# A change to a kernel

A Trainium2 kernel in raw Bass. Each change is traced through the code before it is run; then its result is given, and at the end why.

## The inputs

From the reference program:

~~~python
D_MODEL = 2048
BATCH = 1
SEQ = 256
DEPTH = 1
GRID_W = 64
CTX_LEN = 256
EPS = 1e-6
N_MOD = 6
D_MIX = D_MODEL
D_FOURIER = D_MIX // 2
N_FOURIER_GROUPS = 4
FOURIER_GROUP = D_FOURIER // N_FOURIER_GROUPS
D_SSM = D_MIX - D_FOURIER
SSM_HEAD_DIM = 64
SSM_HEADS = D_SSM // SSM_HEAD_DIM
SSM_GROUPS = 2
SSM_STATE = 128
SSM_CONV = 3
SSM_CHUNK = 128
D_BC = SSM_GROUPS * SSM_STATE
D_XBC = D_SSM + 2 * D_BC
OFF_Z = D_FOURIER
OFF_XBC = OFF_Z + D_SSM
OFF_DT = OFF_XBC + D_XBC
D_IN_PROJ = OFF_DT + 2 * SSM_HEADS
PEER_HEADS = 8
PEER_TOPK = 16
PEER_N_KEYS = 128
PEER_EXPERTS = PEER_N_KEYS * PEER_N_KEYS
PEER_KEY_DIM = 128
PEER_HALF = PEER_KEY_DIM // 2
PEER_TOKEN_BLOCK = 128
kernel_name = 'fourier_ssd_peer_hybrid_dit'
~~~

The reference program's inputs, by name, type and shape:

~~~text
x: float32 [1, 256, 2048]
c: float32 [1, 2048]
ctx: float32 [1, 256, 2048]
c_ctx: float32 [2048]
w_mod: float32 [1, 2048, 12288]
b_mod: float32 [1, 12288]
g_pre_mix: float32 [1, 2048]
g_post_mix: float32 [1, 2048]
g_pre_ffn: float32 [1, 2048]
g_post_ffn: float32 [1, 2048]
w_in: float32 [1, 2048, 3616]
w_fmix: float32 [1, 4, 256, 256]
conv_w: float32 [1, 3, 1536]
conv_b: float32 [1, 1536]
dt_bias_f: float32 [1, 16]
dt_bias_b: float32 [1, 16]
a_log_f: float32 [1, 16]
a_log_b: float32 [1, 16]
d_skip_f: float32 [1, 16]
d_skip_b: float32 [1, 16]
ssm_norm_w: float32 [1, 1024]
w_out: float32 [1, 2048, 2048]
w_query: float32 [1, 2048, 1024]
sub_keys_1: float32 [1, 8, 128, 64]
sub_keys_2: float32 [1, 8, 128, 64]
expert_u: float32 [1, 16384, 2048]
expert_v: float32 [1, 16384, 2048]
~~~

## The kernel

This version passes the check below. Parts that the changes do not touch are left out, as marked.

~~~python
from contextlib import ExitStack
import concourse.bass as bass
from concourse import mybir
F32 = mybir.dt.float32
U32 = mybir.dt.uint32
ALU = mybir.AluOpType
ACT = mybir.ActivationFunctionType
AX = mybir.AxisListType
P = 128
D = 2048
KT = D // P
NQ = 512
EPS = 1e-6
HEADS, HD = 16, 64
OFF_XBC, OFF_DT = 2048, 3584
XBLK, BBLK, NBLK = 8, 10, 12
GROUPS = 4
NF = 129
PH = 8
TOPK = 16
NKEYS = 128
UNITS = 2 * PH
GR = 4
NU = 8
EARLY = 5
U_EARLY = 20
BUF = 4
PARTS = 4
HALF = D // 2
BLK = PH * TOPK
DENSE = UNITS - 2
N_DENSE = DENSE * TOPK
SLOTS = [BLK, N_DENSE - BLK]
BATCH = 4
BATCHES = P // BATCH
V_SLOTS = 4
TILES = 4
LAST_TILES = 3
# ... lines 39 to 46 stand in the diff
N_RING = 4
ROWS = [m for kind, i in ITEMS for m in {"u": [], "pair": [i, i + 1], "full": [i]}[kind]]
GAIN_AT = 200
TAILS, MORE_TAILS = 4, 8
MASKED = -1e30
LOWEST = -3.0e38
C_C, C_CTX, C_BMOD, C_GPM, C_GQM, C_GPF, C_GQF, C_CW, C_CB, C_NW = 0, 16, 32, 128, 144, 160, 176, 192, 228, 240
NCOL = 248
K_ID, K_ONE, K_TU, K_TL, K_MF, K_MB = range(6)
NCST = 6
KIB = 256
RING = ([("in", OFF_XBC + n * NQ) for n in range(3)]
        + [("in", n * NQ) for n in range(4)]
        + [("out", n * NQ) for n in range(4)]
        + [("query", n * NQ) for n in range(2)])
R_XBC, R_FZ, R_OUT, R_QUERY = 0, 3, 7, 11
CHUNKS = 8
SET_OF = [0, 1, 2, 0, 1, 2, 1, 2]
SET_USE = [SET_OF[:c + 1].count(SET_OF[c]) for c in range(CHUNKS)]
SET_FREE = [0, 0, 0, 1, 2, 3, 5, 6]
AHEAD = 4
PIECES = 4
DT_AT = AHEAD + 1
MID_QUOTA = [3, 1, 4, 9, 9, 2, 4]
LATE_QUOTA = [4, 1, 1, 4, 1, 21]
LATE = 5
ROOT_G, ROOT_Y, ROOT_X, ROOT_F = 4, 6, 7, 10
OUT_ORDER = [(0, 0), (0, 1), (1, 0), (1, 1), (2, 0), (3, 0), (2, 1), (3, 1)]
TAIL_QUOTA = [0, 1, 3, 5, 8, 8, 8, 7, 7, 7, 6, 4]
ROWS_AT = (2, 0)
SUMS_AT = {(1, 0): 6, (1, 1): 7}
H2T_AT = 4
EXP_AT = 3
KEYS_AFTER, PAIRS_AFTER = 1, 5
FIRST_KEYS_AFTER, FIRST_PAIRS_AFTER, FIRST_WEIGHTS_AFTER = 4, 9, 3
WEIGHTS_AFTER = 15
STATES = [(2, 0), (3, 0), (3, 1), (2, 1), (0, 0), (1, 1)]
def xbc_bank(b):
    return b if b < AHEAD else 6 if b == AHEAD else b % 2
def ring_count(k):
    return 16 * U_EARLY // EARLY + sum(32 if kind == "pair" else 16 for kind, _ in ITEMS[k % N_RING:k + 1:N_RING])
def build(nc, x, ctx_in, w_mod, w_in, w_fmix, w_out, w_query, k1t, k2t, expert_u, expert_v,
          cols_in, rows_in, cst_in, dft_in, iota_in, out):
    with ExitStack() as ctx:
        arena = ctx.enter_context(nc.sbuf_tensor("arena", [P, 207 * KIB], F32))
        PS = ctx.enter_context(nc.psum_tensor("PS", [P, 8, NQ], F32))
        def sem(name):
            return ctx.enter_context(nc.semaphore(name))
# ... lines 95 to 141 left out
        oh1, oh2 = [[at(160 + 4 * a + 2 * b, BATCH * P).rearrange("p (t i) -> p t i", t=BATCH) for b in range(2)] for a in range(2)]
        eT, coefT = at(180.5, 2 * P).rearrange("p (a t) -> p a t", a=2), at(181.5, P)
# ... lines 144 to 170 left out
        used = [0]
        def small(n, space=misc, dtype=F32):
            a = used[0]
            used[0] += n
            assert used[0] <= 896
# ... lines 176 to 191 left out
        iota128 = small(P)
# ... lines 193 to 205 left out
        def per_head(v, d, t):
            return dth(v)[:, d, t, :].unsqueeze(2).to_broadcast([P, HEADS, HD])
        def heads(a):
            return a.rearrange("p (h c) -> p h c", h=HEADS)
        small_in = sem("small_in")
        row_in = [sem(f"row_in{t}") for t in range(4)]
        mid_in, late_in = sem("mid_in"), sem("late_in")
        keys_in = sem("keys_in")
        ring_in = [sem(f"ring_in{s}") for s in range(2)]
        piece_in = [sem(f"piece_in{i}") for i in range(PIECES)]
        chunk_in = [sem(f"chunk_in{i}") for i in range(3)]
        tail_in = [sem(f"tail_in{s}") for s in range(MORE_TAILS)]
        act_order, dve_order, pool_order = sem("act_order"), sem("dve_order"), sem("pool_order")
        s2_ready, ssq_ready, var_ready, std_ready = sem("s2_ready"), sem("ssq_ready"), sem("var_ready"), sem("std_ready")
        xn_ready, xt_ps, ht_evac, ht_copied = sem("xn_ready"), sem("xt_ps"), sem("ht_evac"), sem("ht_copied")
        mod_ps, modrow_evac, modT_ps, ht_mod = sem("mod_ps"), sem("modrow_evac"), sem("modT_ps"), sem("ht_mod")
        mod_read = sem("mod_read")
        pads, s2pad_ready = sem("pads"), sem("s2pad_ready")
        shf_ready, betapart_ready = sem("shf_ready"), sem("betapart_ready")
        ht_shift, beta_ps, beta_ready = sem("ht_shift"), sem("beta_ps"), sem("beta_ready")
        xbc_ps, convin_evac, convmid_ready, cv_ready = sem("xbc_ps"), sem("convin_evac"), sem("convmid_ready"), sem("cv_ready")
        tr_ps, row_evac = sem("tr_ps"), sem("row_evac")
        tail_used, col_ps = sem("tail_used"), sem("col_ps")
        dt_ps, exp_in, ln_ready, adt_ready, cum_ps = sem("dt_ps"), sem("exp_in"), sem("ln_ready"), sem("adt_ready"), sem("cum_ps")
        cum_ready, dec_ready, wst_ready = sem("cum_ready"), sem("dec_ready"), sem("wst_ready")
        h_ps, h_evac, gt_ps, gt_evac = sem("h_ps"), sem("h_evac"), sem("gt_ps"), sem("gt_evac")
        decay_in = [sem(f"decay_in{d}") for d in range(2)]
        d_ready, e_ready, m_ready = sem("d_ready"), sem("e_ready"), sem("m_ready")
        w_ready, st_ps, st_used, y_ps, y_used, y_init = sem("w_ready"), sem("st_ps"), sem("st_used"), sem("y_ps"), sem("y_used"), sem("y_init")
        o_ps, o_used = sem("o_ps"), sem("o_used")
        pq_ps, pq_evac = sem("pq_ps"), sem("pq_evac")
        at_ps, at_evac, yf_ps, odd_evac, yf_evac = [sem(n) for n in (
            "at_ps", "at_evac", "yf_ps", "odd_evac", "yf_evac")]
        yg_ready, gsq_ready, yn_ready, yt_ps, yt_evac = [sem(n) for n in (
            "yg_ready", "gsq_ready", "yn_ready", "yt_ps", "yt_evac")]
        wo_ps, wo_evac = sem("wo_ps"), sem("wo_evac")
        vec_ready, rows_ps, rows_evac = sem("vec_ready"), sem("rows_ps"), sem("rows_evac")
        dram_out, grow_in = sem("dram_out"), sem("grow_in")
        x1_ready, h2_ready = [sem(n) for n in (
            "x1_ready", "h2_ready")]
        h2T_ps, h2T_evac, q_ps, q_evac, keys_zero, sc_ps, sc_evac = [sem(n) for n in (
            "h2T_ps", "h2T_evac", "q_ps", "q_evac", "keys_zero", "sc_ps", "sc_evac")]
        u_in = [sem(f"u_in{s}") for s in range(NU)]
        v_in = [sem(f"v_in{s}") for s in range(V_SLOTS)]
# ... lines 250 to 257 stand in the diff
        nmax_ready, eexp_ready, idx_ready, gate_ready = sem("nmax_ready"), sem("eexp_ready"), sem("idx_ready"), sem("gate_ready")
        u_used, v_used, coef_ready = sem("u_used"), sem("v_used"), sem("coef_ready")
        gelu_ready, coef_done, route_step = [sem(n) for n in (
            "gelu_ready", "coef_done", "route_step")]
        tailc_ready, dtpart_ready = sem("tailc_ready"), sem("dtpart_ready")
        fsq_ready, out_ready, out_done = [sem(n) for n in (
            "fsq_ready", "out_ready", "out_done")]
        block = ctx.enter_context(nc.Block())
        def chain(eng, order):
            count = [0]
            def step(ins):
                count[0] += 1
                ins.then_inc(order, 1)
                eng.wait_ge(order, count[0])
            return step
        N_SMALL = 4
        @block.sync
        def _(sp):
            wide = {"in": w_in, "out": w_out, "query": w_query}
            def ring_load(j):
                i = j - 2
                if i >= R_OUT:
                    sp.wait_ge(wo_ps, OUT_ORDER.index((i - R_OUT, 1)) + 1)
                elif i >= R_FZ:
                    sp.wait_ge(h_ps, 2 * (i - R_FZ + 1))
                elif i == R_XBC:
                    sp.wait_ge(beta_ps, 1)
                elif i > R_XBC:
                    sp.wait_ge(xbc_ps, 4 * (i - R_XBC + 1))
                elif j == R_XBC + 1:
                    sp.wait_ge(mod_ps, 4)
                name, c0 = RING[j]
                src = wide[name].rearrange("(k p) n -> p k n", p=P)[:, :, c0:c0 + NQ]
                for i in range(PIECES):
                    part = slice(i * KT // PIECES, (i + 1) * KT // PIECES)
                    sp.dma_start(wring[j % 2][:, part], src[:, part]).then_inc(ring_in[j % 2], 16)
            def first_piece(i):
                part = slice(i * KT // PIECES, (i + 1) * KT // PIECES)
                src = w_in.rearrange("(k p) n -> p k n", p=P)[:, part, OFF_XBC:OFF_XBC + NQ]
                sp.dma_start(wring[R_XBC][:, part], src).then_inc(piece_in[i], 16)
            def chunk_load(c):
# ... lines 299 to 307 left out
            for dst, src in ((cols, cols_in), (cst[:, 0:K_TU], cst_in[:, 0:K_TU]), (rowv, rows_in.to_broadcast([P, 128])), (fixed, iota_in)):
                sp.dma_start(dst, src).then_inc(small_in, 16)
# ... lines 310 to 324 left out
            def decay_load(i):
                c, d = divmod(i, 2)
                r0 = 64 * d + HEADS * c
                src = cum_dram[r0:r0 + HEADS, :].rearrange("h l -> (h l)").unsqueeze(0).to_broadcast([P, HEADS * P])
# ... lines 329 to 333 left out
            def grow_load(v):
                src = rows_dram[KT * v:KT * v + KT, :].rearrange("k p -> (k p)").unsqueeze(0).to_broadcast([P, D])
# ... lines 336 to 376 left out
            def tile_load(i):
                if i == 0:
                    sp.wait_ge(u_used, U_EARLY)
                elif i == 2:
                    sp.wait_ge(idx_ready, UNITS)
                elif i == 3:
                    sp.wait_ge(g_ps, 2 * BATCHES)
# ... lines 384 to 395 left out
            for i in range(2 * PARTS):
                t, q = divmod(i, PARTS)
                part = slice(q * D // PARTS, (q + 1) * D // PARTS)
# ... lines 399 to 402 left out
        def _(pool):
# ... lines 404 to 438 left out
            for c in range(2):
                nc.gpsimd.tensor_tensor(heads(yssm[c]), heads(xs[:, c, :]),
                                        skip[0].unsqueeze(2).to_broadcast([P, HEADS, HD]), ALU.mult).then_inc(y_init, 1)
# ... lines 442 to 472 left out
            def gather_u(n):
                if n % TOPK == 0:
                    pool.wait_ge(idx_ready, n // TOPK + 1)
                if n < U_EARLY:
                    if n == EARLY - 1:
                        pool.wait_ge(h2_ready, 2)
                    if n >= EARLY:
                        pool.wait_ge(u_used, n - EARLY + 1)
                    gather(expert_u, early[n % EARLY], early_in[n % EARLY], n)
                    return
                if n == U_EARLY:
                    pool.wait_ge(q_ps, UNITS)
                if n >= U_EARLY + NU:
                    pool.wait_ge(u_used, n - NU + 1)
                s = (n - U_EARLY) % NU
                gather(expert_u, uslot[s], u_in[s], n)
            def gather_v(m):
                if m == 0:
                    pool.wait_ge(dram_out, 80)
                if m >= V_SLOTS:
                    pool.wait_ge(v_used, m - V_SLOTS + 1)
                gather(expert_half, vslot[m % V_SLOTS], v_in[m % V_SLOTS], m, idx_left)
            def item_load(k):
                kind, i = ITEMS[k]
                slot, arrived = bring[k % N_RING], early_in[k % N_RING]
                if k == 0:
                    pool.wait_ge(sc_ps, UNITS)
                elif k in (1, 2):
                    pool.wait_ge(v_used, V_PE)
                elif k == 3:
                    pool.wait_ge(idx_ready, UNITS)
                if k >= N_RING:
                    before, j = ITEMS[k - N_RING]
                    if before == "u":
                        pool.wait_ge(u_used, j + 1)
                    else:
                        pool.wait_ge(row_added, ROWS.index(j + 1 if before == "pair" else j) + 1)
                if kind == "u" and i % TOPK == 0:
                    pool.wait_ge(idx_ready, i // TOPK + 1)
                if kind == "pair":
                    gather(expert_half, slot[:, 0:HALF], arrived, i, idx_left)
# ... lines 514 to 540 stand in the diff
                item_load(k)
        @block.scalar
        def _(act):
            step = chain(act, act_order)
            A = nc.scalar.activation
            act.wait_ge(small_in, 16 * N_SMALL)
            A(s2[:, :, 0], cols[:, C_C:C_C + KT], ACT.Silu).then_inc(s2_ready, 1)
            A(s2[:, :, 1], cols[:, C_CTX:C_CTX + KT], ACT.Silu).then_inc(s2_ready, 1)
            for t in range(4):
                act.wait_ge(row_in[t], 16)
                if t:
                    act.wait_ge(ssq_ready, t)
                A(square_out, (xrow + ctxrow)[t], ACT.Square, accum_out=ssq[:, t:t + 1]).then_inc(ssq_ready, 1)
                act.wait_ge(var_ready, t + 1)
                A(rstd[:, t:t + 1], rstd[:, t:t + 1], ACT.Sqrt).then_inc(std_ready, 1)
            def hT_out(t):
                for q in range(4):
                    act.wait_ge(xt_ps, 4 * t + q + 1)
                    A(hT[:, t // 2, 4 * q:4 * q + 4, (t % 2) * P:(t % 2 + 1) * P],
                      PS[:, 4 + q, :].rearrange("p (k t) -> p k t", k=4), ACT.Copy).then_inc(ht_evac, 1)
            def modrow_out(c):
                act.wait_ge(mod_ps, c + 1)
                if c >= 2:
                    act.wait_ge(modT_ps, c - 1)
                A(modrow[c % 2], PS[:, 4, :], ACT.Copy).then_inc(modrow_evac, 1)
            hT_out(1)
            hT_out(3)
            for c in range(CHUNKS):
                modrow_out(c)
            act.wait_ge(beta_ps, 1)
            A(betapart, PS[:, 4, :], ACT.Copy).then_inc(betapart_ready, 1)
            act.wait_ge(pads, 8)
            def conv_in(b):
                act.wait_ge(xbc_ps, b + 1)
                if b >= 2:
                    act.wait_ge(convmid_ready, b - 1)
                ns = 2 if b < BBLK else 1
                if b < AHEAD:
                    act.wait_ge(beta_ready, 1)
                    for s in range(2):
                        ins = A(convin[b % 2][:, s, 1:257], PS[:, xbc_bank(b), 256 * s:256 * s + 256], ACT.Identity, bias=beta[:, b, s:s + 1])
# ... lines 582 to 595 left out
            def rows_out(b):
                act.wait_ge(tr_ps, b + 1)
                src = PS[:, 2 + b % 2, :].rearrange("p (t c) -> p t c", t=4)
                dst = xs[:, :, b * P:(b + 1) * P] if b < XBLK else brow[:, :, b - XBLK, :]
                A(dst, src, ACT.Copy).then_inc(row_evac, 1)
# ... lines 601 to 625 left out
            def fz_out(j):
# ... lines 627 to 630 left out
                dst = (frow if j < 4 else zrow)[t][:, c * NQ:(c + 1) * NQ]
                A(dst, PS[:, j % 2, :], ACT.Copy if j < 4 else ACT.Silu).then_inc(h_evac, 1)
# ... lines 633 to 692 left out
            def wo_out(n, t):
                act.wait_ge(wo_ps, OUT_ORDER.index((n, t)) + 1)
                ps = PS[:, (n % 2) * 2 + t, :]
                dst = yrow[t][:, n * NQ:(n + 1) * NQ]
                step(A(dst, ps, ACT.Square, accum_out=ysq[:, 4 * t + n:4 * t + n + 1]))
                A(dst, ps, ACT.Copy).then_inc(wo_evac, 1)
# ... lines 699 to 721 left out
            def scores_out(u):
                act.wait_ge(sc_ps, u + 1)
# ... lines 724 to 731 left out
            for u in range(UNITS):
                t, h = divmod(u, PH)
# ... lines 734 to 743 left out
            scores_out(UNITS - 1)
            softmax_exp(1)
            def slots_out(blk):
                act.wait_ge(slots_ps, 2 * blk + 1)
                if blk:
                    act.wait_ge(oh1_ready, BATCHES)
                used = slice(0, SLOTS[blk])
                A(eT[used, 0, :], PS[used, 2, 0:P], ACT.Copy)
                A(eT[used, 1, :], PS[used, 2, P:2 * P], ACT.Copy, scale=1.0 if blk else -1.0).then_inc(slots_evac, 1)
            def coef_out(blk):
                act.wait_ge(slots_ps, 2 * blk + 2)
                A(coefT[0:SLOTS[blk], :], PS[0:SLOTS[blk], 3, 0:P], ACT.Copy).then_inc(slots_evac, 1)
            def second_halves(b):
                act.wait_ge(slots_evac, 2)
                if b >= 2:
                    act.wait_ge(g_ps, b - 1)
                o = oh2[b % 2]
                for i in range(BATCH):
                    ins = A(o[:, i, :], iota128, ACT.Abs, bias=eT[:, 1, b * BATCH + i:b * BATCH + i + 1])
                step(ins)
                step(A(o, o, ACT.Relu, scale=-1.0, bias=1.0))
                for i in range(BATCH):
                    ins = A(o[:, i, :], o[:, i, :], ACT.Copy, scale=coefT[:, b * BATCH + i:b * BATCH + i + 1])
                ins.then_inc(oh2_ready, 1)
            def g_out(b):
                blk, t = divmod(b * BATCH, P)
                act.wait_ge(g_ps, b + 1)
                A(G[blk][:, :, t:t + BATCH], PS[:, 6 + b % 2, :].rearrange("p (t i) -> p i t", t=BATCH), ACT.Copy).then_inc(g_evac, 1)
            def diagonal(m):
                if m >= DIAGS:
                    act.wait_ge(v_used, m - DIAGS + 1)
                A(diag_slot[m % DIAGS], ident, ACT.Copy, scale=coef[:, m:m + 1]).then_inc(coef_ready, 1)
            def unit(u):
                p = u % BUF
                for g in range(TOPK // GR):
                    act.wait_ge(u_used, u * TOPK + GR * (g + 1))
                    if g == 0:
                        act.wait_ge(gate_ready, u + 1)
                    A(gelu[:, p, GR * g:GR * g + GR], dots[:, p, GR * g:GR * g + GR], ACT.Gelu).then_inc(gelu_ready, 1)
                    act.wait_ge(gelu_ready, u * (TOPK // GR) + g + 1)
                    for j in range(GR * g, GR * g + GR):
                        n = u * TOPK + j
                        A(coef[:, n:n + 1], gelu[:, p, j:j + 1], ACT.Copy, scale=gate[:, p, j:j + 1]).then_inc(coef_done, 1)
                    act.wait_ge(coef_done, u * TOPK + GR * (g + 1))
                    if g == 0 and 1 <= u < UNITS - 1:
                        softmax_exp(u + 1)
                    first = u * TOPK + GR * g
                    for n in range(first, first + GR):
                        for m in V_AT.get(n + 6, []):
                            diagonal(m)
                    for n in range(first, first + GR):
                        if n == T_AT:
                            slots_out(0)
# ... lines 797 to 806 stand in the diff
            for m in V_LATE[1]:
                diagonal(m)
            for b in range(BATCHES):
                g_out(BATCHES + b)
                for m in V_LATE.get(b + 2, []) if b else []:
                    diagonal(m)
            for u in range(DENSE, UNITS):
                unit(u)
            def square(b, src, col):
                A(squares[b], src, ACT.Square, accum_out=fsq[:, col:col + 1]).then_inc(fsq_ready, 1)
            def last_root(blk):
                act.wait_ge(var_ready, ROOT_F + blk + 1)
                A(fss[:, blk:blk + 1], fss[:, blk:blk + 1], ACT.Sqrt).then_inc(std_ready, 1)
            act.wait_ge(row_added, BLK - V_PE)
            act.wait_ge(tile_used, NKEYS // 2)
            square(0, acc[0], 0)
            A(warm, ident[:, 0:1], ACT.Sqrt)
            act.wait_ge(row_added, len(ROWS))
            act.wait_ge(tile_used, NKEYS - LAST_TILES)
            square(1, acc[1][:, 0:HALF], 4)
            act.wait_ge(blk_done, 1)
            square(2, PS[:, 2:4, :].rearrange("p b n -> p (b n)"), 1)
            last_root(0)
            for h in range(2):
                act.wait_ge(right_added, h + 1)
                part = slice(HALF + h * NQ, HALF + (h + 1) * NQ)
                A(squares[3][:, h * NQ:(h + 1) * NQ], acc[1][:, part], ACT.Square, accum_out=fsq[:, 5 + h:6 + h]).then_inc(fsq_ready, 1)
            last_root(1)
        @block.vector
        def _(dve):
            step = chain(dve, dve_order)
            V = nc.vector
            tt, stt, ts = V.tensor_tensor, V.scalar_tensor_tensor, V.tensor_scalar
            step(V.memset(s2pad, 0.0))
            step(V.memset(tails[:, 2 * KT:4 * KT], 0.0))
            dve.wait_ge(s2_ready, 2)
            V.tensor_copy(s2pad[:, :, 0:2], s2).then_inc(s2pad_ready, 1)
            def normalise(t):
                r = rstd[:, t:t + 1]
                dve.wait_ge(ssq_ready, t + 1)
                ts(r, ssq[:, t:t + 1], 1.0 / D, EPS, ALU.mult, ALU.add).then_inc(var_ready, 1)
# ... lines 848 to 851 left out
                ts(xn[t % 2], (xrow + ctxrow)[t], r, None, ALU.mult).then_inc(xn_ready, 1)
# ... lines 853 to 866 left out
            def mod_columns(c):
                ks = slice(4 * (c % 4), 4 * (c % 4) + 4)
# ... lines 869 to 871 left out
                tt((modc if c < 4 else shf)[:, ks], got, cols[:, b0:b0 + 4].unsqueeze(2).to_broadcast([P, 4, 2]),
                   ALU.add).then_inc(mod_read, 1)
                dve.wait_ge(mod_read, c + 1)
            for c in range(4):
                mod_columns(c)
                ks = slice(4 * c, 4 * c + 4)
                gain = cols[:, C_GPM + 4 * c:C_GPM + 4 * c + 4].unsqueeze(2).to_broadcast([P, 4, 2])
                step(stt(scl[:, ks], modc[:, ks], 1.0, gain, ALU.add, ALU.mult))
                for k in range(4 * c, 4 * c + 4):
                    for s in range(2):
                        ts(hT[:, s, k, :], hT[:, s, k, :], scl[:, k, s:s + 1], None, ALU.mult).then_inc(ht_mod, 1)
# ... lines 883 to 885 left out
            def tail_tiles(n0, n1):
                for n in range(n0, n1):
                    half, k = divmod(n, KT)
# ... lines 889 to 895 left out
                    if k == 0:
                        if half in (2, 3):
                            dve.wait_ge(col_ps, half - 1)
                        ins = ts(acc, tile, s2[:, k, 0:1], None, ALU.mult)
# ... lines 900 to 903 left out
            def conv(b):
# ... lines 905 to 910 left out
                step(ts(mid, src[:, 0:ns, 1:257], w[1], cols[:, C_CB + b:C_CB + b + 1], ALU.mult, ALU.add))
# ... lines 912 to 915 left out
            for k in range(KT):
                for s in range(2):
                    ts(hT[:, s, k, :], hT[:, s, k, :], shf[:, k, s:s + 1], None, ALU.add).then_inc(ht_shift, 1)
# ... lines 919 to 921 left out
            for b in range(NBLK):
                conv(b)
                if b == DT_AT + 1:
                    dve.wait_ge(dt_ps, 2)
                    bias = rowv[:, 0:32].rearrange("p (d h) -> p d h", d=2).unsqueeze(2).to_broadcast([P, 2, 4, HEADS])
                    step(V.tensor_copy(dth(dt_raw), PS[:, 6, 0:128].rearrange("p (t d h) -> p d t h", t=4, d=2)))
                    for d in range(2):
                        step(tt(dth(dt_raw)[:, d], dth(dt_raw)[:, d], rowv[:, 16 * d:16 * d + 16].unsqueeze(1).to_broadcast([P, 4, HEADS]), ALU.add))
# ... lines 930 to 932 left out
                    for d in range(2):
                        ea = rowv[:, 32 + 16 * d:48 + 16 * d].unsqueeze(1).to_broadcast([P, 4, HEADS])
                        stt(dth(adt)[:, d], dth(dt)[:, d], -1.0, ea, ALU.mult, ALU.mult).then_inc(adt_ready, 1)
                if b == DT_AT + 3:
                    dve.wait_ge(cum_ready, 1)
                    ts(iota128, PS[:, 6, 256:384], -1.0, None, ALU.add)
                    tt(wst, PS[:, 6, 128:256], cum, ALU.subtract).then_inc(exp_in, 1)
                    dve.wait_ge(dec_ready, 3)
                    tt(wst, wst, dt, ALU.mult).then_inc(wst_ready, 1)
# ... lines 942 to 944 left out
            def d_make(i):
                c, d = divmod(i, 2)
                dve.wait_ge(decay_in[d], 16 * (c + 1))
                cm = dth(cum)[:, d, c, :].unsqueeze(2).to_broadcast([P, HEADS, P])
                mask = cst[:, K_MF + d, :].unsqueeze(1).to_broadcast([P, HEADS, P])
                step(tt(h3(E[d]), h3(E[d]), cm, ALU.subtract))
                stt(h3(E[d]), h3(E[d]), 0.0, mask, ALU.min, ALU.add).then_inc(d_ready, 1)
            def m_make(i):
                c, d = divmod(i, 2)
# ... lines 954 to 956 left out
                for g in range(2):
                    gt = GT[:, g, c, :].unsqueeze(1).to_broadcast([P, 8, P])
                    tt(e4[:, g], e4[:, g], gt, ALU.mult).then_inc(m_ready, 1)
# ... lines 960 to 963 left out
            def st_decay(n, new, old):
                t, d = STATES[n]
                step(tt(heads(new), heads(old), per_head(dec, d, t), ALU.mult))
            def st_update(n, new, old):
# ... lines 968 to 971 left out
                tt(n2, n2, PS[:, 6:8, :], ALU.add).then_inc(st_used, 1)
                dve.wait_ge(st_used, n + 1)
            def y_add(c):
# ... lines 975 to 977 left out
                tt(y2, y2, PS[:, 6:8, :], ALU.add).then_inc(y_used, 1)
                dve.wait_ge(y_used, c + 1)
            def o_add(i):
                c, d = divmod(i, 2)
                dve.wait_ge(o_ps, i + 1)
                tt(heads(R[:, 0:1024]), PS[:, 6:8, :].rearrange("p b (h c) -> p (b h) c", c=HD),
# ... lines 984 to 987 left out
                step(tt(yssm[c], yssm[c], R[:, 0:1024], ALU.add))
            def yf_add(g):
                dve.wait_ge(odd_evac, g + 1)
                even = PS[:, 4, 0:2 * NF].rearrange("p (b n) -> p b n", b=2)
                step(tt(catF[:, 2 * g:2 * g + 2, 0:NF], even, odd, ALU.add))
                tt(catF[:, 2 * g:2 * g + 2, 255:P:-1], even[:, :, 1:P], odd[:, :, 1:P], ALU.subtract).then_inc(yf_evac, 1)
            def y_gate(c):
                dve.wait_ge(h_evac, 8)
                tt(yssm[c], yssm[c], zrow[c], ALU.mult).then_inc(yg_ready, 1)
# ... lines 997 to 1001 left out
                ts(rs, gsq[:, 2 * c:2 * c + 2], 1.0 / NQ, EPS, ALU.mult, ALU.add).then_inc(var_ready, 1)
                dve.wait_ge(std_ready, ROOT_G + c + 1)
                step(V.reciprocal(rs, rs))
                for g in range(2):
                    yg = yssm[c][:, g * NQ:(g + 1) * NQ]
                    ts(yg, yg, rs[:, g:g + 1], None, ALU.mult).then_inc(yn_ready, 1)
            dve.wait_ge(mid_in, 32)
            dve.wait_ge(col_ps, 4)
            tt(tailc[:, 0:2, :], PS[:, 7, 256:288].rearrange("p (v k) -> p v k", v=2),
# ... lines 1011 to 1013 left out
            tt(g1, g1, cols[:, C_GQM:C_GQM + KT], ALU.mult).then_inc(vec_ready, 1)
# ... lines 1015 to 1050 left out
            def yt_out(c):
                dve.wait_ge(yt_ps, c + 1)
                nw = cols[:, C_NW:C_NW + 8].unsqueeze(2).to_broadcast([P, 8, P])
                src = PS[:, 6 - 4 * c:8 - 4 * c, :].rearrange("p b (k t) -> p (b k) t", t=P)
                tt(catS[:, :, c * P:(c + 1) * P], src, nw, ALU.mult).then_inc(yt_evac, 1)
# ... lines 1056 to 1059 left out
            step(tt(c1, PS[:, 5, 272:288], cols[:, C_BMOD + 64:C_BMOD + 80], ALU.add))
# ... lines 1061 to 1063 left out
            step(tt(gf, PS[:, 4, 16:32], cols[:, C_BMOD + 80:C_BMOD + 96], ALU.add))
            tt(gf, gf, cols[:, C_GQF:C_GQF + KT], ALU.mult).then_inc(vec_ready, 1)
            for t in range(2):
                dve.wait_ge(row_in[t], 32)
            def x1_make(t):
# ... lines 1069 to 1071 left out
                ts(r, r, 1.0 / D, EPS, ALU.mult, ALU.add).then_inc(var_ready, 1)
# ... lines 1073 to 1076 left out
                tt(xrow[t], xrow[t], yrow[t], ALU.add).then_inc(x1_ready, 1)
            def x1_variance(t):
                dve.wait_ge(ssq_ready, 4 + t + 1)
                ts(xsq[:, t:t + 1], xsq[:, t:t + 1], 1.0 / D, EPS, ALU.mult, ALU.add).then_inc(var_ready, 1)
            def h2_make(t):
# ... lines 1082 to 1087 left out
                tt(h2row[t], h2row[t], Grow[1], ALU.add).then_inc(h2_ready, 1)
# ... lines 1089 to 1099 left out
            def pick_keys(u):
                dve.wait_ge(sc_evac, u + 1 if u <= 1 else UNITS)
# ... lines 1102 to 1106 left out
                go(tt(c3, v12[:, 0, :].unsqueeze(2).to_broadcast([P, TOPK, TOPK]),
                      v12[:, 1, :].unsqueeze(1).to_broadcast([P, TOPK, TOPK]), ALU.add))
            def pick_pairs(u):
                p, top = u % 2, tops[u % 2]
                top16(top, pos, cand, cand_cut)
                ts(nmax[:, p:p + 1], top[:, 0:1], -1.0, None, ALU.mult).then_inc(nmax_ready, 1)
                go(ts(posh[:, 0, :], pos, 4, None, ALU.logical_shift_right))
                go(ts(posh[:, 1, :], pos, TOPK - 1, None, ALU.bitwise_and))
                for a in range(2):
                    go(tt(onehot, posh[:, a, :].unsqueeze(2).to_broadcast([P, TOPK, TOPK]),
                          iota16.unsqueeze(1).to_broadcast([P, TOPK, TOPK]), ALU.is_equal))
                    go(tt(onehot, onehot, i12f[:, a, :].unsqueeze(1).to_broadcast([P, TOPK, TOPK]), ALU.mult))
                    go(V.tensor_reduce(e_all[a][:, u * TOPK:(u + 1) * TOPK], onehot, AX.X, ALU.add))
                e1, e2 = [e[:, u * TOPK:(u + 1) * TOPK] for e in e_all]
                at_u = slice(u * TOPK, (u + 1) * TOPK)
                if u < DENSE:
                    go(stt(idx[:, at_u], e1, float(NKEYS), e2, ALU.mult, ALU.add))
                    ts(idx_left[:, at_u], idx[:, at_u], 1, None, ALU.logical_shift_left).then_inc(idx_ready, 1)
                else:
                    stt(idx[:, at_u], e1, float(NKEYS), e2, ALU.mult, ALU.add).then_inc(idx_ready, 1)
            def weights(u):
                p = u % 2
                dve.wait_ge(eexp_ready, u + 1)
                go(V.reciprocal(esum[:, p:p + 1], esum[:, p:p + 1]))
                ts(gate[:, u % BUF, :], eexp[p], esum[:, p:p + 1], None, ALU.mult).then_inc(gate_ready, 1)
                dve.wait_ge(gate_ready, u + 1)
            def dot(n):
                u, j = divmod(n, TOPK)
                if n < U_EARLY:
                    rows = early[n % EARLY]
                    dve.wait_ge(early_in[n % EARLY], 16 * (n // EARLY + 1))
                elif n >= N_DENSE:
                    k = ITEMS.index(("u", n))
                    rows = bring[k % N_RING]
                    dve.wait_ge(early_in[k % N_RING], ring_count(k))
                else:
                    s = (n - U_EARLY) % NU
                    rows = uslot[s]
                    dve.wait_ge(u_in[s], 16 * ((n - U_EARLY) // NU + 1))
                V.tensor_tensor_reduce(out=rows, in0=rows, in1=h2row[u // PH], scale=1.0,
                                       scalar=0.0, op0=ALU.mult, op1=ALU.add,
                                       accum_out=dots[:, u % BUF, j:j + 1]).then_inc(u_used, 1)
# ... lines 1149 to 1164 stand in the diff
                if m == V_PE:
                    dve.wait_ge(v_used, V_PE)
                    ins = stt(a, row, c, PS[:, 0:2, :].rearrange("p b n -> p (b n)"), ALU.mult, ALU.add)
                elif m == BLK:
                    dve.wait_ge(g_ps, 2 * BATCHES)
                    ins = ts(a[:, 0:HALF], row, c, None, ALU.mult)
                elif m < N_DENSE:
                    ins = stt(a[:, 0:HALF], row, c, a[:, 0:HALF], ALU.mult, ALU.add)
                elif m == N_DENSE:
                    ts(a[:, HALF:D], row[:, HALF:D], c, None, ALU.mult)
                    ins = stt(a[:, 0:HALF], row[:, 0:HALF], c, a[:, 0:HALF], ALU.mult, ALU.add)
                else:
                    ins = stt(a, row, c, a, ALU.mult, ALU.add)
                ins.then_inc(row_added, 1)
                dve.wait_ge(row_added, ROWS.index(m) + 1)
            def item(k):
                kind, i = ITEMS[k]
                if kind == "u":
                    dot(i)
                    return
                row = bring[k % N_RING]
                dve.wait_ge(coef_done, i + 2 if kind == "pair" else i + 1)
                dve.wait_ge(early_in[k % N_RING], ring_count(k))
                if kind == "full":
                    add_row(i, row)
                else:
                    add_row(i, row[:, 0:HALF])
                    add_row(i + 1, row[:, HALF:D])
            def close(blk):
                f = fss[:, blk:blk + 1]
                dve.wait_ge(fsq_ready, {0: 3, 1: 5}[blk])
                n = {0: 2, 1: 3}[blk]
                step(V.tensor_reduce(f, fsq[:, 4 * blk:4 * blk + n], AX.X, ALU.add))
                ts(f, f, 1.0 / D, EPS, ALU.mult, ALU.add).then_inc(var_ready, 1)
                if blk:
                    for h in range(2):
                        part = slice(HALF + h * NQ, HALF + (h + 1) * NQ)
                        tt(grown[1][:, part], acc[1][:, part], Grow[3][:, part], ALU.mult)
                else:
                    tt(grown[0][:, HALF:D], PS[:, 2:4, :].rearrange("p b n -> p (b n)"), Grow[3][:, HALF:D], ALU.mult)
                dve.wait_ge(std_ready, ROOT_F + blk + 1)
                step(V.reciprocal(f, f))
                for q in range(PARTS):
                    part = slice(q * D // PARTS, (q + 1) * D // PARTS)
                    src = acc[0][:, part] if blk == 0 and q < PARTS // 2 else grown[blk][:, part]
                    stt(x1row[blk][:, part], src, f, x1row[blk][:, part], ALU.mult, ALU.add).then_inc(out_ready, 1)
            pick_keys(0)
            x1_variance(1)
            pick_pairs(0)
            h2_make(1)
            for n in range(N_DENSE):
                dot(n)
                if n in weights_after:
                    weights(weights_after[n])
                if n in keys_after:
# ... lines 1220 to 1226 stand in the diff
            for k in range(len(ITEMS)):
                item(k)
                if ITEMS[k] == ("u", N_DENSE + TOPK - 1):
                    weights(UNITS - 1)
                if ITEMS[k] == ("pair", GAIN_AT):
                    dve.wait_ge(fsq_ready, 1)
                    dve.wait_ge(grow_in, 96)
                    step(tt(acc[0], acc[0], Grow[3][:, 0:HALF], ALU.mult))
            dve.wait_ge(tile_used, NKEYS - LAST_TILES)
            tt(grown[1][:, 0:HALF], acc[1][:, 0:HALF], Grow[3][:, 0:HALF], ALU.mult)
            dve.wait_ge(blk_done, 1)
            close(0)
            for h in range(2):
                part = slice(HALF + h * NQ, HALF + (h + 1) * NQ)
                dve.wait_ge(blk_done, 2 + h)
                tt(acc[1][:, part], acc[1][:, part], PS[:, 4 + h, :], ALU.add).then_inc(right_added, 1)
            dve.wait_ge(right_added, 2)
            close(1)
        @block.tensor
        def _(pe):
            M = nc.tensor.matmul
            def ring_wait(j):
                n = len([i for i in range(j % 2, j + 1, 2) if i != R_XBC])
                pe.wait_ge(ring_in[j % 2], 16 * PIECES * n)
            def row_transposes(t):
                pe.wait_ge(xn_ready, t + 1)
                for q in range(4):
                    if t >= 2:
                        pe.wait_ge(ht_copied if t == 2 else ht_evac, q + 1)
                    for i in range(4):
                        k = 4 * q + i
                        ins = nc.tensor.transpose(PS[:, 4 * (t % 2) + q, i * P:(i + 1) * P], xn[t % 2][:, k * P:(k + 1) * P], ident)
                    ins.then_inc(xt_ps, 1)
            def mod_product(c):
                g = SET_OF[c]
                pe.wait_ge(chunk_in[g], 16 * PIECES * SET_USE[c])
                pe.wait_ge(modrow_evac, c) if c else pe.wait_ge(ht_evac, 8)
                for i in range(4):
                    for j in range(4):
                        ins = M(PS[32 * j:32 * j + 32, 4, :], s2pad[:, 4 * i + j, :], chunk_set[g][i][:, j, :],
                                start=(i == 0), stop=(i == 3), tile_position=(0, 32 * j))
# ... lines 1268 to 1289 left out
            def xbc(b):
# ... lines 1291 to 1297 left out
                dst = PS[:, xbc_bank(b), 0:256 * ns]
                for k in range(KT):
# ... lines 1300 to 1302 left out
                    o = dst.rearrange("p (s t) -> p s t", s=2) if ns == 2 else dst
# ... lines 1304 to 1385 left out
            def half_chunk(j):
                c, t = divmod(j, 2)
# ... lines 1388 to 1414 left out
            def y_state(i):
                c, d = divmod(i, 2)
# ... lines 1417 to 1549 left out
            def query(u):
                t, h = divmod(u, PH)
# ... lines 1552 to 1561 left out
            def key_scores(u):
                t, h = divmod(u, PH)
# ... lines 1564 to 1568 left out
                M(PS[:, 6 + u % 2, 0:256], qT[:, h, t * P:(t + 1) * P], keys[:, h, :], start=True, stop=True).then_inc(sc_ps, 1)
            h2_transposes(0)
            for u in range(UNITS):
# ... lines 1572 to 1578 left out
            key_scores(UNITS - 1)
# ... lines 1580 to 1585 left out
            def slot_transposes(blk):
                pe.wait_ge(idx_ready, (PH, DENSE)[blk])
                if blk:
                    pe.wait_ge(slots_evac, 2)
                part = slice(blk * BLK, blk * BLK + SLOTS[blk])
                nc.tensor.transpose(PS[0:SLOTS[blk], 2, 0:P], e_all[0][:, part], ident)
                nc.tensor.transpose(PS[0:SLOTS[blk], 2, P:2 * P], e_all[1][:, part], ident).then_inc(slots_ps, 1)
            def coef_transpose(blk):
                pe.wait_ge(coef_done, blk * BLK + SLOTS[blk])
                nc.tensor.transpose(PS[0:SLOTS[blk], 3, 0:P], coef[:, blk * BLK:blk * BLK + SLOTS[blk]], ident).then_inc(slots_ps, 1)
            def scatter(b):
                pe.wait_ge(oh1_ready, b + 1)
                pe.wait_ge(oh2_ready, b + 1)
                pe.wait_ge(g_evac, b - 1) if b >= 2 else pe.wait_ge(sc_evac, UNITS)
                used = slice(0, SLOTS[b // BATCHES])
                for i in range(BATCH):
                    ins = M(PS[:, 6 + b % 2, i * P:(i + 1) * P], oh1[b % 2][used, i, :], oh2[b % 2][used, i, :], start=True, stop=True)
                ins.then_inc(g_ps, 1)
            def all_experts(i, blk):
                for h in range(2):
                    ins = M(PS[:, 2 + 2 * blk + h, :], G[blk][:, i, :], tile[i % TILES][:, h * NQ:(h + 1) * NQ], start=(i == 0), stop=(i == NKEYS - 1))
                    if i == NKEYS - 1 and blk + h:
                        ins.then_inc(blk_done, 1)
                return ins
            for n in range(N_DENSE):
                if n == T_AT:
                    slot_transposes(0)
                    coef_transpose(0)
                if n == T_MORE:
# ... lines 1615 to 1617 left out
                if n in G_AT:
                    scatter(G_AT[n])
            coef_transpose(1)
            for b in range(BATCHES):
                scatter(BATCHES + b)
                for m in V_LATE.get(b, []):
                    expert_rows(m)
            pe.wait_ge(g_evac, 2 * BATCHES)
# ... lines 1626 to 1629 left out
            for blk in range(2):
                for i in range(NKEYS - LAST_TILES, NKEYS):
                    pe.wait_ge(tile_in[i % TILES], 16 * (i // TILES + 1))
                    all_experts(i, blk)
# ... lines 1634 to 1672 left out
~~~

## The check

Each version is built for the chip and then run in the instruction-level simulator with its race detector on. The run must end, and the outputs must be finite and agree with the reference within bounds. A version can fail by a data race, a semaphore race, a deadlock, NaN or inf, wrong values, a read of memory that it has not written, or a refusal by the build. The simulator fills memory that was never written with NaN and refuses most reads of bytes that still belong to an earlier tile.

## Change 1, to the kernel above

~~~diff
--- before.py
+++ after.py
@@ -39,8 +39,8 @@
 DIAGS = 5
 V_SPREAD, V_PE = 86, 96
 V_AT = {n: [m for m in range(V_SPREAD) if 28 + 9 * m // 4 == n] for n in range(N_DENSE)}
-G_AT = {146 + 2 * b: b for b in range(BATCHES)}
-T_AT, T_MORE = 140, 214
+H_AT, G_AT, OUT_AT = [{n + 2 * b: b for b in range(BATCHES)} for n in (146, 152, 154)]
+T_AT, T_MORE = 140, 218
 V_LATE = {1: [86, 87, 88, 89], 5: [90], 9: [91], 13: [92], 17: [93], 21: [94], 25: [95]}
 ITEMS = [x for i in range(2 * TOPK) for x in (("u", N_DENSE + i), ("pair", V_PE + 2 * i))]
 ITEMS += [x for i in range(2 * TOPK) for x in (("pair", V_PE + 4 * TOPK + 2 * i), ("full", N_DENSE + i))]
@@ -250,8 +250,8 @@
         blk_done = sem("blk_done")
         right_added = sem("right_added")
         tile_in = [sem(f"tile_in{s}") for s in range(TILES)]
-        slots_ps, slots_evac, oh1_ready, oh2_ready = [sem(n) for n in (
-            "slots_ps", "slots_evac", "oh1_ready", "oh2_ready")]
+        slots_ps, slots_evac, oh1_ready, oh2_raw, oh2_ready = [sem(n) for n in (
+            "slots_ps", "slots_evac", "oh1_ready", "oh2_raw", "oh2_ready")]
         g_ps, g_evac, tile_used, row_added = [sem(n) for n in (
             "g_ps", "g_evac", "tile_used", "row_added")]
         early_in = [sem(f"early_in{s}") for s in range(EARLY)]
@@ -514,27 +514,23 @@
                     gather(expert_half, slot[:, HALF:D], arrived, i + 1, idx_left)
                 else:
                     gather(expert_u if kind == "u" else expert_v, slot, arrived, i)
-            def first_halves(b):
-                blk, t = divmod(b * BATCH, P)
-                pool.wait_ge(slots_evac, {0: 1, 1: 3}[blk])
-                if b == 0:
-                    pool.wait_ge(sc_ps, UNITS)
-                if b >= 2:
-                    pool.wait_ge(g_ps, b - 1)
-                used = slice(0, SLOTS[blk])
-                for i in range(BATCH):
-                    ins = nc.gpsimd.tensor_scalar(oh1[b % 2][used, i, :], iota128[used], eT[used, 0, t + i:t + i + 1], None, ALU.is_equal)
-                ins.then_inc(oh1_ready, 1)
+            def weigh_halves(b):
+                t = b * BATCH - P
+                used = slice(0, SLOTS[1])
+                if b == BATCHES:
+                    pool.wait_ge(slots_evac, 4)
+                pool.wait_ge(oh2_raw, b - BATCHES + 1)
+                nc.gpsimd.tensor_tensor(oh2[b % 2][used], oh2[b % 2][used],
+                                        coefT[used, t:t + BATCH].unsqueeze(2).to_broadcast([SLOTS[1], BATCH, P]),
+                                        ALU.mult).then_inc(oh2_ready, 1)
             pool.wait_ge(col_ps, 8)
             for n in range(N_DENSE):
                 gather_u(n)
                 for m in V_AT[n]:
                     gather_v(m)
-                if n in G_AT:
-                    first_halves(G_AT[n])
             item_load(0)
             for b in range(BATCHES):
-                first_halves(BATCHES + b)
+                weigh_halves(BATCHES + b)
                 for m in V_LATE.get(b, []):
                     gather_v(m)
             for k in range(1, len(ITEMS)):
@@ -797,10 +793,10 @@
                             coef_out(0)
                         if n == T_MORE:
                             slots_out(1)
-                        if n + 4 in G_AT:
-                            second_halves(G_AT[n + 4])
-                        if n in G_AT:
-                            g_out(G_AT[n])
+                        if n in H_AT:
+                            second_halves(H_AT[n])
+                        if n in OUT_AT:
+                            g_out(OUT_AT[n])
             for u in range(DENSE):
                 unit(u)
             coef_out(1)
@@ -1149,16 +1145,20 @@
             keys_after = {FIRST_KEYS_AFTER: 1} | {TOPK * (r - 1) + KEYS_AFTER: r for r in range(2, UNITS)}
             pairs_after = {FIRST_PAIRS_AFTER: 1} | {TOPK * (r - 1) + PAIRS_AFTER: r for r in range(2, UNITS)}
             weights_after = {FIRST_WEIGHTS_AFTER: 0} | {TOPK * (r - 1) + WEIGHTS_AFTER: r for r in range(1, UNITS)}
+            def one_hot(dst, a, b):
+                blk, t = divmod(b * BATCH, P)
+                n = SLOTS[blk]
+                return tt(dst[b % 2][0:n], iota128[0:n].unsqueeze(1).to_broadcast([n, BATCH, P]),
+                          eT[0:n, a, t:t + BATCH].unsqueeze(2).to_broadcast([n, BATCH, P]), ALU.is_equal)
+            def first_halves(b):
+                dve.wait_ge(slots_evac, 1 if b < BATCHES else 3)
+                if b == 0:
+                    dve.wait_ge(sc_ps, UNITS)
+                if b >= 2:
+                    dve.wait_ge(g_ps, b - 1)
+                one_hot(oh1, 0, b).then_inc(oh1_ready, 1)
             def second_halves(b):
-                t = b * BATCH - P
-                used = slice(0, SLOTS[1])
-                if b == BATCHES:
-                    dve.wait_ge(slots_evac, 4)
-                dve.wait_ge(g_ps, b - 1)
-                for i in range(BATCH):
-                    ins = ts(oh2[b % 2][used, i, :], iota128[used], eT[used, 1, t + i:t + i + 1], coefT[used, t + i:t + i + 1],
-                             ALU.is_equal, ALU.mult)
-                ins.then_inc(oh2_ready, 1)
+                one_hot(oh2, 1, b).then_inc(oh2_raw, 1)
             def add_row(m, row):
                 a = acc[m // BLK]
                 c = coef[:, m:m + 1]
@@ -1220,7 +1220,10 @@
                     pick_keys(keys_after[n])
                 if n in pairs_after:
                     pick_pairs(pairs_after[n])
+                if n in G_AT:
+                    first_halves(G_AT[n])
             for b in range(BATCHES, 2 * BATCHES):
+                first_halves(b)
                 second_halves(b)
             pick_keys(UNITS - 1)
             pick_pairs(UNITS - 1)
~~~

### Trace

1. Hunks in diff order.
- Constants: `H_AT`, `G_AT`, `OUT_AT` start at 146, 152 and 154 with step 2; `T_MORE` goes from 214 to 218.
- Semaphores: `oh2_raw` is new.
- Pool: `first_halves` (writes `oh1`) goes; `weigh_halves` multiplies `oh2` by `coefT` in place, waits on `slots_evac` and `oh2_raw`, and increments `oh2_ready`.
- Scalar: `second_halves` is keyed by `H_AT` and `g_out` by `OUT_AT`; PSUM banks 6 and 7 are read by `g_out`.
- Vector: `one_hot` is new; `first_halves` now writes `oh1` here; `second_halves` writes raw `oh2` and increments `oh2_raw`.
- Vector loop: `first_halves` runs at `G_AT` for block 0, and before each `second_halves` for block 1.

2. Numbers. BATCHES = 128/4 = 32, `SLOTS` = [128, 96], N_DENSE = 224. H_AT covers 146..208, G_AT 152..214, OUT_AT 154..216. All keys lie below 224, so every batch b = 0..31 is issued once by each engine. T_MORE = 218 lies after 216, so the `slots_out(1)` call follows `g_out(31)`.

3. Operands of `one_hot`. `iota128[0:n]` becomes [n, 4, 128], and `eT[0:n, a, t:t+4]` unsqueezed becomes [n, 4, 128]; the destination `oh1[b % 2][0:n]` is [n, 4, 128]. All operands are SBUF, and both inputs are sliced from row 0 of their tensors. For b = 33 the divmod gives blk 1, t = 4, and n = 96. The `is_equal` form with broadcast inputs already appears in `pick_pairs`. The shapes agree.

4. `weigh_halves` operands. At b = 32, t = 0; at b = 63, t = 124, and `coefT[used, 124:128]` ends at the edge. Shapes are [96, 4, 128] on both sides. There is no PSUM operand, so the Trainium skill's rule that GpSimd cannot reach PSUM is respected.

5. Does the moved `first_halves` lose a wait? The old one had `slots_evac` 1 or 3, `sc_ps` UNITS at b = 0, and `g_ps` b - 1 from b = 2. The new one has the same three. Reuse of `oh1[0]` at b = 2 waits for `g_ps` 1, meaning scatter(0) has read it. `slots_out(1)` overwrites `eT` behind `act.wait_ge(oh1_ready, BATCHES)`, and the 32 block-0 increments now come from Vector after its reads of `eT`. That guard holds.

6. Can `oh2` be overwritten too early in block 1? Vector's `second_halves(b)` has no `g_ps` wait of its own, but `first_halves(b)` just before it on the same queue waits for `g_ps` b - 1, so scatter(b - 2) is finished with `oh2[b % 2]`. Pool then waits for `oh2_raw` b - 31, and scatter(b) waits for `oh2_ready` b + 1. The chain is closed. Pool's first increment also needs `slots_evac` 4, after ACT has passed `g_out(31)`, hence after all 32 of ACT's increments of `oh2_ready`. No mixing of the two writers is visible.

7. Now the order of waits in block 0. Scalar code at each n is
`if n in H_AT: second_halves(H_AT[n])`, then
`if n in OUT_AT: g_out(OUT_AT[n])`.
At n = 146, 148, 150, 152 the halves b = 0, 1, 2, 3 run, with no `g_out` at all. `second_halves(2)` needs `g_ps` 1 and `second_halves(3)` needs `g_ps` 2.

8. Are those first trips satisfied? scatter(0) needs `oh1_ready` 1 and `oh2_ready` 1, and, having b < 2, `sc_evac` UNITS. Vector issues `first_halves(0)` after dot(152) and `first_halves(1)` after dot(154). Is Vector blocked from getting there by Scalar? `second_halves(2)` sits in Scalar's group 148..151 of unit 9. Vector's dots up to 154 hang on gathers, on `pick_keys`/`pick_pairs`, on weights and, from 153, on `first_halves(0)`, whose `slots_evac` 1 comes from Scalar's `slots_out(0)` at n = 140. Within 148..154 the schedule has `pick_pairs(10)` at n = 16·9 + 5 = 149, and `weights(9)` was at 143, its `softmax_exp(9)` having been issued in unit 8. Nothing printed there needs Scalar's group 148..151 to end. The body of `softmax_exp` is left out, but its place in unit 9 is group 0 (144..147), where it needs `nmax_ready` from `pick_pairs(10)`, reached at 149. So scatters 0 and 1 run, and `g_ps` reaches 2.

9. At n = 154, in Scalar's group 152..155: H_AT[154] = 4 and OUT_AT[154] = 0. `second_halves(4)` comes first and runs `act.wait_ge(g_ps, b - 1)`, that is `g_ps` >= 3. The third increment is scatter(2)'s `ins.then_inc(g_ps, 1)`.

10. What does scatter(2) wait for? `pe.wait_ge(g_evac, b - 1) if b >= 2` gives `g_evac` >= 1. The only printed increment of `g_evac` is in `g_out`, and the first call is `g_out(0)`, which needs `g_ps` 1 (already there) but sits on Scalar behind `second_halves(4)`. Scalar's queue is in order, and a wait at its head holds what follows. So Scalar waits for PE, and PE waits for an instruction of Scalar that cannot start.

11. Could something else supply `g_ps` 3 or `g_evac` 1? `tile_load` expects `g_ps` to total `2 * BATCHES`, which the 64 scatters alone account for, and PE waits for `g_evac` `2 * BATCHES`, which the 64 `g_out` calls account for. A spare increment in an omitted line would contradict those totals. The cycle is closed.

12. Was the old spacing free of it? There, `second_halves(b)` ran at n = 142 + 2b and `g_out(b)` at 146 + 2b, a lag of two batches. At `second_halves(4)`, n = 150, `g_out(0)` at 146 and `g_out(1)` at 148 had already been issued. Then `g_evac` 1 was available for scatter(2). The new lag is (154 - 146)/2 = four batches, while the double buffers permit at most three with this order inside one n: `second_halves(b)` needs `g_out(b - 4)` before it, and only `g_out(b - 5)` has been issued.

13. The stall spreads. Vector's `first_halves(4)` at n = 160 waits for `g_ps` 3, so the dots stop there; Pool's gathers then stop on `u_used`. No engine has a way round it.

14. Weighing. The new operands, the `oh1`/`oh2` reuse and the `oh2_ready` hand-over to Pool show no fault in the printed lines. The Scalar–PE cycle at n = 154 depends on no timing and holds on every schedule, before any output is written. The forecast is a hang, with Scalar in `second_halves(4)` and PE in scatter(2).

Verdict before the run: it deadlocks (chance of passing: 3 in 100).

### Result

The version deadlocked.

~~~text
DeadlockException: Deadlock detected!
simulate(): machine quiescent with 45 timeline(s) still parked — deadlock:
  core 0 I-1696: parked on SemWait { wait: SyncWait { sync_type: semaphore, id: 246, ant_name: Some("v_used"), wait_mode: sem_ge_imm, wait_value: Some(59), wait_reg: None }, receive_overhead_ns: 8 }
  core 0 I-206: parked on SemWait { wait: SyncWait { sync_type: semaphore, id: 243, ant_name: Some("idx_ready"), wait_mode: sem_ge_imm, wait_value: Some(16), wait_reg: None }, receive_overhead_ns: 0 }
  core 0 I-3719: parked on SemWait { wait: SyncWait { sync_type: semaphore, id: 232, ant_name: Some("g_ps"), wait_mode: sem_ge_imm, wait_value: Some(3), wait_reg: None }, receive_overhead_ns: 8 }
[cut]
~~~

## Trying a fix

Steps 9 to 12 found this cycle. The parked `g_ps` wait for 3 fits `second_halves(4)`, ahead of `g_out(0)` at n = 154; the cut message names no engine. The repair can issue `g_out(b - 4)` before `second_halves(b)`; swapping the two ifs keeps every constant.

~~~diff
--- before.py
+++ after.py
@@ -794,8 +794,8 @@
                         if n == T_MORE:
                             slots_out(1)
+                        if n in OUT_AT:
+                            g_out(OUT_AT[n])
                         if n in H_AT:
                             second_halves(H_AT[n])
-                        if n in OUT_AT:
-                            g_out(OUT_AT[n])
             for u in range(DENSE):
                 unit(u)
~~~

With the swap, `second_halves(b)` needs scatter(b - 2), which needs `g_out(b - 4)`, now issued just before it. That scatter stands at n + 2 on PE, and the diagonals already issued reach past n + 2. Vector's `first_halves(b - 2)` needs only scatter(b - 4). The risk is block 1, which the hang hid: three engines now hand over `oh2`, and left-out lines may share its memory. The printed waits cover the hand-over, so a pass is likely. Chance of passing: 85 in 100.

The patched version passed the check.

The run confirms that the cycle is gone and that the three-engine hand-over of `oh2` in block 1 passes; the patched version was not run on a chip. The patch cures the fault and keeps every part of the change. Starting `H_AT` at 148 would also break the cycle by the printed waits; it was not run. The forecast's "needs only scatter(b - 4)" leaves out `slots_evac` 1, already met, the `sc_ps` wait of `first_halves(0)`, and the dots up to n + 2 that Vector runs first. Its shared memory was a guess at left-out lines.

## Why change 1 failed

The deciding rule is arithmetic from the printed waits: `second_halves(b)` needs `g_out(b - 4)` already issued on the same in-order queue. Before the change a lag of two batches guaranteed that, although the halves also came first. A chip would hang too (not run): the Trainium skill's PSUM page calls ScalarE's queue strict FIFO, and these semaphore waits can never be met.

The trace in hindsight. The forecast was right, and by the real cause. Steps 9 and 10 decided it; step 12's bound of three batches recounts correctly. The one `g_ps` wait for 3 that the cut message shows also fits Vector's `first_halves(4)`, so the message alone does not single out Scalar; the printed waits and the pass after the swap do.

Step 13 is false in "Pool's gathers then stop on `u_used`". Vector finishes dot(160) before `first_halves(4)`, so `u_used` reaches 161. `gather_u(167)` needs only 160. `gather_v(62)` comes next, because 28 + 9·62//4 = 167, and it waits for `v_used` 62 - 4 + 1 = 59, the value the message prints for I-1696, likely Pool's.

Step 8 rested on the left-out body of `softmax_exp`; the parked `g_ps` >= 3 fits `g_ps` having reached 2, as it said. The trace named no second fault, and the patched version showed none.

To carry over. When a change moves the issue points of a producer and a drain on one in-order engine, compute the lag in batches and the order inside a shared step. Then, where a wait's chain of suppliers leads back to that same engine, check that the supplier there is issued before the wait.
